# A change to a kernel

A Trainium2 kernel in raw Bass. Each change is traced through the code before it is run; then its result is given, and at the end why.

## The inputs

From the reference program:

~~~python
D_MODEL = 2048
BATCH = 1
SEQ = 256
DEPTH = 2
DEC_BATCH = 8
DEC_SEQ = 4
PAST_LEN = 2048
PAGE_SIZE = 128
MIX_WIDTH = D_MODEL
SWA_WIDTH = MIX_WIDTH // 2
RET_WIDTH = MIX_WIDTH - SWA_WIDTH
SWA_HEADS = 8
SWA_KV_HEADS = 2
SWA_HEAD_DIM = SWA_WIDTH // SWA_HEADS
WINDOW = 128
BLOCK = WINDOW
RET_HEADS = 4
RET_KEY_DIM = RET_WIDTH // RET_HEADS
RET_VAL_DIM = RET_WIDTH // RET_HEADS
RET_CHUNK = 128
ROPE_BASE = 10000.0
N_BUCKETS = 32
MAX_DISTANCE = 128
EPS = 1e-6
_FF_RAW = -(-8 * D_MODEL // 3)
D_FF = -(-_FF_RAW // 256) * 256
_SEG = (SWA_HEADS * SWA_HEAD_DIM, SWA_KV_HEADS * SWA_HEAD_DIM, SWA_KV_HEADS * SWA_HEAD_DIM,
        RET_HEADS * RET_KEY_DIM, RET_HEADS * RET_KEY_DIM, RET_HEADS * RET_VAL_DIM, RET_WIDTH)
IN_COLS = sum(_SEG)
SPLITS = tuple(int(s) for s in np.cumsum(_SEG)[:-1])
kernel_name = "hymba_swa_sink_retention_decode_step"
_drawn_inputs = setup_inputs
def setup_inputs(seed: int = 0) -> dict:
    key = jax.random.key(seed)
    ks = jax.random.split(key, 16)
    f32 = jnp.float32
    kv_shape = (DEPTH, DEC_BATCH, WINDOW, SWA_KV_HEADS, SWA_HEAD_DIM)
    return {
        "x_prompt": jax.random.normal(ks[0], (BATCH, SEQ, D_MODEL), f32),
        "x_sample": jax.random.normal(ks[1], (DEC_BATCH, DEC_SEQ, D_MODEL), f32),
        "cache_k_win": jax.random.normal(ks[2], kv_shape, f32),
        "cache_v_win": jax.random.normal(ks[3], kv_shape, f32),
        "state_ret": 0.5 * jax.random.normal(ks[4], (DEPTH, DEC_BATCH, RET_HEADS, RET_KEY_DIM, RET_VAL_DIM), f32),
        "rel_bias": 0.5 * jax.random.normal(ks[5], (N_BUCKETS, SWA_HEADS), f32),
        "w_in": jax.random.normal(ks[6], (DEPTH, D_MODEL, IN_COLS), f32) * D_MODEL ** -0.5,
        "sinks": 0.5 * jax.random.normal(ks[7], (DEPTH, SWA_HEADS), f32),
        "w_o": jax.random.normal(ks[8], (DEPTH, MIX_WIDTH, D_MODEL), f32) * MIX_WIDTH ** -0.5,
        "norm_mix": 1.0 + 0.05 * jax.random.normal(ks[9], (DEPTH, D_MODEL), f32),
        "norm_ffn": 1.0 + 0.05 * jax.random.normal(ks[10], (DEPTH, D_MODEL), f32),
        "w_gate_up": jax.random.normal(ks[11], (DEPTH, D_MODEL, 2 * D_FF), f32) * D_MODEL ** -0.5,
        "w_down": jax.random.normal(ks[12], (DEPTH, D_FF, D_MODEL), f32) * D_FF ** -0.5,
        "norm_final": 1.0 + 0.05 * jax.random.normal(ks[13], (D_MODEL,), f32),
    }
def setup_inputs(seed=0):
    import zlib
    import numpy as np
    out = dict(_drawn_inputs(seed))
    spreads = {}
    factors = {'sinks': 6.715}
    for name, (base, spread) in spreads.items():
        noise = np.random.default_rng([zlib.crc32(name.encode()), seed]).standard_normal(out[name].shape)
        drawn = base * np.exp(spread * noise) if base else spread * noise
        out[name] = __import__('jax').numpy.asarray(drawn.astype(out[name].dtype))
    for name, factor in factors.items():
        out[name] = (out[name] * factor).astype(out[name].dtype)
    return out
~~~

## The kernel

This version passes the check below. Parts that the changes do not touch are left out, as marked.

~~~python
from contextlib import ExitStack
import concourse.bass as bass
from concourse import mybir
F32 = mybir.dt.float32
F32R = mybir.dt.float32r
ACT = mybir.ActivationFunctionType
ALU = mybir.AluOpType
AX = mybir.AxisListType
P = 128
D_MODEL = 2048
DEPTH = 2
NP = 256
DB = 8
DT = 4
NS = DB * DT
T = NP + NS
KT = D_MODEL // P
D_FF = 5632
FT = D_FF // P
HEADS = 8
KV = 2
WIN = 128
RH = 4
EPS = 1e-6
SCALE = float(P) ** -0.5
KSCALE = float(256) ** -0.5
PAIR = 2 * P
IN_K, IN_V, IN_QR, IN_KR, IN_VR, IN_GR = 1024, 1280, 1536, 2560, 3584, 4608
COPIES = P // NS
R_IN, R_O, R_FFN, R_DOWN = 0, 22, 30, 74
ROUNDS = 98
P_IN, P_O, P_FFN, P_DOWN = 0, 22, 30, 74
PAIRS_PER_ACC = 41
FULL = (4, 4, 4, 4)
DOWN_ROUNDS = (FULL, FULL, (4, 4, 2, 2))
CREDIT = 2
X_PIECES = ((0, 2), (2, 4), (4, 8), (8, 12), (12, 16))
LEAD = 3
GLEAD = 6
OWN = 4
XLEN = 3 * P
TABLES = {}
# ... lines 43 to 48 left out
TABLE_COLS = _at
FIRST_COLS = TABLES["cos"][0]
BANK_USES = {
# ... lines 52 to 59 left out
BANK_OF = {n: b for uses in BANK_USES.values() for n, b in uses}
def _count(part, bank):
    return sum(1 for _, b in BANK_USES[part] if b == bank)
def use_number(name, layer, group=0):
    bank = BANK_OF[name]
    part = next(k for k, uses in BANK_USES.items() if name in dict(uses))
    names = [n for n, b in BANK_USES[part] if b == bank]
    pre, grp, post = (_count(k, bank) for k in ("pre", "group", "post"))
    at = layer * (pre + RH * grp + post) + names.index(name)
    if part == "group":
        return at + group * grp + pre
    if part == "post":
        return at + pre + RH * grp
    return at
def hybrid_trunk(nc, xT, cache_kT, cache_k, cache_v, state, rel_bias, w_in, sinks, sinksT, w_o, gainsT, w_gate_up,
                 w_down, tables, onehot, yT, new_kp, new_vp, new_rp, new_ks, new_vs, new_rs):
    bias_line = nc.dram_tensor("bias_line", (HEADS, XLEN), F32)
    bias_rows = nc.dram_tensor("bias_rows", (HEADS, P, XLEN), F32)
    with ExitStack() as ctx:
        def sb(name, shape, dt=F32):
            return ctx.enter_context(nc.sbuf_tensor(name, shape, dt))
        def sem(name):
            return ctx.enter_context(nc.semaphore(name))
        x_res = sb("x_res", [P, KT, T])
        xg_hi = sb("xg_hi", [P, KT, T], F32R)
        xg_lo = sb("xg_lo", [P, KT, T], F32R)
# ... lines 86 to 89 left out
        gains = sb("gains", [P, 2 * DEPTH + 1, KT])
# ... lines 91 to 95 left out
        pair_tmp = sb("pair_tmp", [P, 2, T])
# ... lines 97 to 103 left out
        scratch0 = nc.sbuf_base
        hid_hi = sb("hid_hi", [P, FT - KT, T], F32R)
        hid_lo = sb("hid_lo", [P, FT - KT, T], F32R)
        scratch_end = nc.sbuf_base
        at = [scratch0]
        def over(name, shape, dt=F32):
            size = 4
            for n in shape[1:]:
                size *= n
            t = nc.alloc_sbuf_tensor_at(name, shape, dt, offset=at[0])
            at[0] += (size + 31) // 32 * 32
            assert at[0] <= scratch_end, (name, at[0] - scratch_end)
            return t
        qT = over("qT", [P, HEADS, T])
        biasT = over("biasT", [P, 2, NP])
        kcT = over("kcT", [P, 4, P])
        vc = over("vc", [P, 2, PAIR])
        state_o = nc.alloc_sbuf_tensor_at("state_o", [P, PAIR], F32, offset=at[0])
        samp_o = nc.alloc_sbuf_tensor_at("samp_o", [P, P], F32, offset=at[0])
        samp_p = over("samp_p", [P, P + NS])
        samp_pT = over("samp_pT", [P, P])
# ... lines 125 to 129 left out
        rot_tmp = over("rot_tmp", [P, 2, T])
        k_copies = nc.alloc_sbuf_tensor_at("k_copies", [P, 2, P], F32, offset=at[0])
        v_copies = nc.alloc_sbuf_tensor_at("v_copies", [P, 2, P], F32, offset=at[0] + 2 * P * 4)
        gate = over("gate", [P, 2, T])
        kr_tok = over("kr_tok", [P, 2, PAIR])
        vr_tok = over("vr_tok", [P, 2, PAIR])
        k_stack = over("k_stack", [P, PAIR], F32R)
        v_stack = over("v_stack", [P, PAIR], F32R)
        pT = nc.alloc_sbuf_tensor_at("pT", [P, NP + P], F32, offset=at[0])
        ret_sT = over("ret_sT", [P, NP + P + NS])
        cos_std = over("cos_std", [P, T])
        sin_std = over("sin_std", [P, T])
        k_own = nc.alloc_sbuf_tensor_at("k_own", [P, OWN, PAIR], F32R, offset=at[0])
        q_head = over("q_head", [P, 2, NP])
        at[0] += (OWN * PAIR - 2 * NP) * 4
        q_own = nc.alloc_sbuf_tensor_at("q_own", [P, 2, DB * (NS + DT)], F32, offset=at[0])
        probs = [over(f"probs{h}", [P, NP + P]) for h in range(2)]
        stats = over("stats", [P, 24])
        setup_squares = nc.alloc_sbuf_tensor_at("setup_squares", [P, KT, T], F32, offset=scratch0)
        setup_xg = nc.alloc_sbuf_tensor_at("setup_xg", [P, KT // 2, T], F32, offset=scratch0 + KT * T * 4)
        setup_hot = nc.alloc_sbuf_tensor_at("setup_hot", [33, XLEN + HEADS + DEPTH], F32, offset=at[0])
        setup_rows = nc.alloc_sbuf_tensor_at("setup_rows", [HEADS, XLEN + DEPTH], F32, offset=at[0] + 2048)
        st = over("st", [P, 2 * DB, PAIR])
        ps = ctx.enter_context(nc.psum_tensor("ps", [P, 8, 512], F32))
        acc = [ps[:, 0:2, 0:T], ps[:, 2:4, 0:T]]
        def bank(name, cols, parts=P, c0=0, p0=0):
            return ps[p0:p0 + parts, BANK_OF[name], c0:c0 + cols]
        def table(name, parts=P):
            a, b = TABLES[name]
            return cst[0:parts, a:b]
        def samp_heads(kv):
            rows = bank("samp_oT", 64, P, 64 * kv).rearrange("p (x n) -> p x n", n=16)
            return rows[:, 0:4:3, :].rearrange("p b (h t) -> p b h t", h=4)
        ident, ones, eps, cos, sin = (table(n) for n in ("ident", "ones", "eps", "cos", "sin"))
        def over_pair(ap):
            return ap.unsqueeze(1).to_broadcast([P, 2, ap.shape[1]])
        setup_consts = sem("setup_consts")
        consts_loaded = sem("consts_loaded")
        gains_loaded = sem("gains_loaded")
        x_loaded = [sem(f"x_loaded{i}") for i in range(len(X_PIECES))]
        raw_loaded = [sem(f"raw_loaded{s}") for s in range(4)]
        hi_ready = [sem(f"hi_ready{q}") for q in range(4)]
# ... lines 172 to 176 left out
        x_new = sem("x_new")
        xg_hi_ready = sem("xg_hi_ready")
        sq_ready = sem("sq_ready")
        sq_added = sem("sq_added")
        xg_ready = sem("xg_ready")
        qkv_ready = sem("qkv_ready")
        q_staged = sem("q_staged")
# ... lines 184 to 219 left out
        ffn_silu = sem("ffn_silu")
# ... lines 221 to 235 left out
        def multiplied(e, r):
            e.wait_ge(ring_used[3], 2 * r + 3)
        def filled(e, name, layer, group=0):
            e.wait_ge(bank_filled[BANK_OF[name]], use_number(name, layer, group) + 1)
        def free(e, name, layer, group=0):
            e.wait_ge(bank_read[BANK_OF[name]], use_number(name, layer, group) + 1)
        def copied(e, name, layer, group=0):
            e.wait_ge(bank_read[BANK_OF[name]], use_number(name, layer, group) + 2)
        def steady(e):
            e.sem_inc(waited, 1)
        block = ctx.enter_context(nc.Block())
        def load_x(e, i):
            a, b = X_PIECES[i]
            e.dma_start(x_res[:, a:b, :], xT[:, a:b, :]).then_inc(x_loaded[i], 16)
        def piece_of(pair):
            return next(i for i, (a, b) in enumerate(X_PIECES) if a <= 2 * pair < b)
        @block.sync
        def _(sp):
            load_x(sp, 0)
            def load_round(r, w, layer, n, kt0=0, sizes=FULL, chunks=4):
                kt = kt0
                for s in range(chunks):
                    j = 2 * s + 1
                    sp.wait_ge(split_ready[j % 4], 2 * r + j // 4 + 1)
                    block, t = kt // 4, kt % 4
                    src = w[bass.ds(layer, 1), bass.ds(n, 1), block:block + 1, :, t:t + sizes[s], :]
                    sp.dma_start(raw[s][:, 0:sizes[s], :],
                                 src.rearrange("l n b p t c -> p (l n b t) c")).then_inc(raw_loaded[s], 16)
                    kt += sizes[s]
            with sp.Fori(0, DEPTH) as layer:
                r0 = layer * ROUNDS
                for n, col in enumerate((IN_K, IN_V)):
                    load_round(r0 + n, w_in, layer, col // PAIR)
                with sp.Fori(0, 4) as i:
                    load_round(r0 + 2 + i, w_in, layer, i)
                with sp.Fori(0, RH) as g:
                    for n, col in enumerate((IN_QR, IN_KR, IN_VR, IN_GR)):
                        load_round(r0 + 6 + g * 4 + n, w_in, layer, g + col // PAIR)
                with sp.Fori(0, 8) as i:
                    load_round(r0 + R_O + i, w_o, layer, i)
                with sp.Fori(0, FT // 2) as i:
                    load_round(r0 + R_FFN + i * 2, w_gate_up, layer, i)
                    load_round(r0 + R_FFN + i * 2 + 1, w_gate_up, layer, i + FT // 2)
                with sp.Fori(0, 8) as i:
                    for n, sizes in enumerate(DOWN_ROUNDS):
                        load_round(r0 + R_DOWN + i * 3 + n, w_down, layer, i, 16 * n, sizes)
        @block.scalar
        def _(act):
            def split(r, j0, j1, sizes=FULL):
                for j in range(j0, j1):
                    s, q, n = j // 2, j % 4, sizes[j // 2] // 2
                    act.wait_ge(raw_loaded[s], r * 16 + 16)
                    act.wait_ge(ring_used[q], 2 * r + j // 4 + 1)
                    nc.scalar.activation(w_hi[q][:, 0:n, :], raw[s][:, n * (j % 2):n * (j % 2) + n, :],
                                         ACT.Copy).then_inc(hi_ready[q], 1)
            def split_on(r, lead=LEAD, next_lead=None):
                split(r, lead, 8)
                split(r + 1, 0, next_lead or lead)
            def pair_hi(t, norm):
                steady(act)
                for c in range(2):
                    ins = nc.scalar.activation(xg_hi[:, bass.ds(t + c, 1), :], x_res[:, bass.ds(t + c, 1), :],
                                               ACT.Copy, scale=gains[:, norm, bass.ds(t + c, 1)])
                ins.then_inc(xg_hi_ready, 1)
            def pair_squares(t, n):
                act.wait_ge(sq_added, n + 1)
                steady(act)
                nc.scalar.activation(pair_tmp[:], x_res[:, bass.ds(t, 2), :], ACT.Square).then_inc(sq_ready, 1)
            def residual_pair(t, norm, n):
                pair_hi(t, norm)
                pair_squares(t, n)
            def rms(name, layer):
                filled(act, name, layer)
                nc.scalar.activation(rstd[:], bank(name, T), ACT.Sqrt, bias=eps,
                                     scale=1.0 / D_MODEL).then_inc(bank_read[BANK_OF[name]], 1)
            def copy_out(dst, name, cols, parts=P, c0=0, done=True):
                ins = nc.scalar.activation(dst, bank(name, cols, parts, c0), ACT.Copy)
                if done:
                    ins.then_inc(bank_read[BANK_OF[name]], 1)
                return ins
            nc.scalar.preload_act_table(ACT.Square)
            act.dma_start(gains[:], gainsT).then_inc(gains_loaded, 16)
            load_x(act, 1)
            load_x(act, 2)
            act.dma_start(cst[:, 0:FIRST_COLS], tables[:, 0:FIRST_COLS]).then_inc(setup_consts, 16)
            load_x(act, 3)
            load_x(act, 4)
            act.dma_start(cst[:, FIRST_COLS:], tables[:, FIRST_COLS:]).then_inc(consts_loaded, 16)
            act.wait_ge(gains_loaded, 16)
            def first_pair(j):
                act.wait_ge(x_loaded[piece_of(j)], 16)
                if j % 2 == 0:
                    pair_hi(2 * j, 0)
                    return
                own = setup_xg[:, j - 1:j + 1, :]
                for c in range(2):
                    nc.scalar.activation(setup_xg[:, j - 1 + c, :], x_res[:, 2 * j + c, :], ACT.Copy,
                                         scale=gains[:, 0, 2 * j + c:2 * j + c + 1])
                act.drain()
                nc.scalar.activation(xg_hi[:, 2 * j:2 * j + 2, :], own, ACT.Copy).then_inc(xg_hi_ready, 1)
            def first_squares(i):
                part = slice(4 * i, 4 * i + 4)
                nc.scalar.activation(setup_squares[:, part, :], x_res[:, part, :], ACT.Square).then_inc(sq_ready, 2)
            for j in range(8):
                first_pair(j)
                split(0, j, j + 1)
            split(1, 0, 2)
            first_squares(0)
            split(1, 2, 4)
            first_squares(1)
            split(1, 4, 5)
            first_squares(2)
            split(1, 5, 6)
            first_squares(3)
            act.wait_ge(setup_filled, 1)
            nc.scalar.activation(setup_rows[:, 0:XLEN], ps[0:HEADS, 4, 0:XLEN], ACT.Copy).then_inc(bank_read[4], 1)
            nc.scalar.activation(sink_s[:], ps[:, 5, 0:DEPTH], ACT.Copy).then_inc(bank_read[5], 1)
            act.drain().then_inc(rows_ready, 1)
            for layer in range(DEPTH):
                r0 = layer * ROUNDS
# ... lines 356 to 376 left out
                split(r0 + 5, 0, 8)
                split(r0 + 6, 0, GLEAD)
                with act.Fori(0, RH) as g:
                    done = layer * RH + g
                    r = r0 + 6 + g * 4
                    act.wait_ge(qkv_ready, layer * 6 + 6)
                    steady(act)
                    for h in range(2):
                        nc.scalar.activation(q_head[:, h:h + 1, :], qT[:, bass.ds(g + 4 * h, 1), 0:NP], ACT.Copy)
                    for h in range(2):
                        src = qT[:, 4 * h:4 * h + 4, bass.ds(g * 2 * DT + NP, 2 * DT)]
                        ins = nc.scalar.activation(
                            samp_q[:, 32 * h:32 * h + 32].rearrange("p (b h t) -> p b h t", b=2, h=4),
                            src.rearrange("p h (b t) -> p b h t", b=2), ACT.Copy)
                    ins.then_inc(q_staged, 1)
                    split(r, GLEAD, 8)
                    split(r + 1, 0, 1)
                    def exponentials(h):
                        act.wait_ge(negmax_ready, done * 2 + h + 1)
                        s = stats[:, 12 * h:12 * h + 12]
                        nc.scalar.activation(probs[h][:, 0:P], probs[h][:, 0:P], ACT.Exp, bias=s[:, 2:3],
                                             accum_out=s[:, 4:5])
                        nc.scalar.activation(probs[h][:, P:P + NP], probs[h][:, P:P + NP], ACT.Exp,
                                             bias=s[:, 3:4], accum_out=s[:, 5:6])
                        nc.scalar.activation(s[:, 6:8], s[:, 2:4], ACT.Exp,
                                             bias=s[:, 10:11]).then_inc(exp_ready, 1)
                    def normalise(h):
                        act.wait_ge(sum_inverted, done * 2 + h + 1)
                        s = stats[:, 12 * h:12 * h + 12]
                        nc.scalar.activation(probs[h][:, 0:P], probs[h][:, 0:P], ACT.Copy, scale=s[:, 0:1])
                        nc.scalar.activation(probs[h][:, P:P + NP], probs[h][:, P:P + NP], ACT.Copy,
                                             scale=s[:, 1:2]).then_inc(probs_ready, 1)
                    exponentials(0)
                    split(r + 1, 1, 4)
                    normalise(0)
                    exponentials(1)
                    split(r + 1, 4, 6)
                    normalise(1)
                    filled(act, "pT0", layer, g)
                    copy_out(pT[:], "pT0", NP + P)
                    split(r + 1, 6, 7)
                    act.wait_ge(samp_negmax, done + 1)
                    nc.scalar.activation(samp_p[:], samp_p[:], ACT.Exp, bias=stats[:, 21:22],
                                         accum_out=stats[:, 22:23])
                    nc.scalar.activation(stats[:, 23:24], stats[:, 21:22], ACT.Exp,
                                         bias=sink_s[:, bass.ds(layer, 1)]).then_inc(samp_exp, 1)
                    split(r + 1, 7, 8)
                    split(r + 2, 0, 2)
                    def head_hi(h):
                        filled(act, f"pv{h}", layer, g)
                        steady(act)
                        copy_out(cat_hi[:, bass.ds(g + 4 * h, 1), 0:NP], f"pv{h}", NP,
                                 done=False).then_inc(cat_hi_ready, 1)
# ... lines 430 to 444 left out
                    for h in range(2):
                        ins = nc.scalar.activation(
                            cat_hi[:, 4 * h:4 * h + 4, bass.ds(g * 2 * DT + NP, 2 * DT)].rearrange(
                                "p h (b t) -> p b h t", b=2), samp_heads(h), ACT.Copy)
                    ins.then_inc(cat_hi_ready, 1)
                    filled(act, "state_q", layer, g)
# ... lines 451 to 461 left out
                    nc.scalar.activation(k_stack[:], bank("kr_copies", PAIR), ACT.Copy,
                                         scale=table("kdecay_s")[:, bass.ds(g, 1)]).then_inc(k_hi_ready, 1)
                    split(r + 3, 3, 5)
                    filled(act, "vr_tok", layer, g)
                    copy_out(vr_tok[:], "vr_tok", 512)
                    filled(act, "vr_copies", layer, g)
                    nc.scalar.activation(v_stack[:], bank("vr_copies", PAIR), ACT.Copy).then_inc(v_hi_ready, 1)
                    split(r + 3, 5, 7)
                    def own_keys(b0, b1):
                        for b in range(b0, b1):
                            if b >= OWN:
                                filled(act, f"st{b - OWN}", layer, g)
                            nc.scalar.activation(k_own[:, b % OWN, :], k_stack[:].bitcast(F32), ACT.Copy,
                                                 scale=table("own_rows")[:, b:b + 1]).then_inc(own_ready, 1)
                    act.wait_ge(k_stacked, done + 1)
                    own_keys(0, OWN)
# ... lines 478 to 493 left out
                    nc.scalar.activation(rot_tmp[:, 0, :], bank("gnorm", T), ACT.Sqrt, bias=eps,
                                         scale=1.0 / PAIR).then_inc(bank_read[BANK_OF["gnorm"]], 1)
                    act.wait_ge(gate_raw, done + 1)
                    nc.scalar.activation(gate[:], gate[:], ACT.Silu).then_inc(gate_ready, 1)
                    split(r + 4, 4, GLEAD)
                    act.wait_ge(mixed_ready, done + 1)
                    steady(act)
                    nc.scalar.activation(cat_hi[:, bass.ds(g * 2 + HEADS, 2), :], vr[:],
                                         ACT.Copy).then_inc(cat_hi_ready, 1)
                split(r0 + R_O, GLEAD, GLEAD + 1)
                with act.Fori(0, 4) as i:
                    for c in range(2):
                        split_on(r0 + R_O + i * 2 + c, GLEAD + 1)
                        n = layer * 16 + i * 2 + c
                        act.wait_ge(x_new, n + 1)
                        pair_squares(i * 4 + 2 * c, n + 8)
                        pair_hi(i * 4 + 2 * c, layer * 2 + 1)
                split_on(r0 + R_FFN, GLEAD + 1, GLEAD)
                rms("rms_ffn", layer)
                act.wait_ge(mixer_left, layer + 1)
                steady(act)
                nc.scalar.preload_act_table(ACT.Silu)
                def gate_up(i, t_hi, first=False):
                    r = r0 + R_FFN + i * 2
                    n = layer * (FT // 2) + i
                    if not first:
                        split_on(r)
                        split(r + 1, LEAD, 4)
                    act.wait_ge(ffn_gate, n + 1)
                    nc.scalar.activation(pair_tmp[:], pair_tmp[:], ACT.Silu).then_inc(ffn_silu, 1)
                    split(r + 1, GLEAD if first else 4, 8)
                    split(r + 2, 0, LEAD)
                    act.wait_ge(hid_ready32, n + 1)
                    steady(act)
                    nc.scalar.activation(t_hi, pair_tmp[:], ACT.Copy).then_inc(hid_hi_ready, 1)
                gate_up(0, cat_hi[:, 0:2, :], first=True)
                with act.Fori(1, KT // 2) as i:
                    gate_up(i, cat_hi[:, bass.ds(i * 2, 2), :])
                with act.Fori(0, (FT - KT) // 2) as i:
                    gate_up(i + KT // 2, hid_hi[:, bass.ds(i * 2, 2), :])
                split(r0 + R_DOWN, LEAD, LEAD + 1)
                last = layer == DEPTH - 1
                def down_pair(i, c, ends=False):
                    r = r0 + R_DOWN + i * 6 + 3 * c
                    t = i * 4 + 2 * c
                    split(r, LEAD + 1, 8)
                    split(r + 1, 0, 8)
                    split(r + 2, 0, 8, DOWN_ROUNDS[2])
                    if not ends:
                        split(r + 3, 0, LEAD + 1)
                    n = layer * 16 + 8 + i * 2 + c
                    if ends:
                        act.wait_ge(sq_added, n + 8 + 1)
                        for k in range(2):
                            act.wait_ge(x_new, n + 1 + k)
                            nc.scalar.activation(pair_tmp[:, k, :], x_res[:, t + k, :],
                                                 ACT.Square).then_inc(sq_ready, 1)
                    else:
                        act.wait_ge(x_new, n + 1)
                        pair_squares(t, n + 8)
                    if last:
                        act.drain()
                        for k in range(2):
                            ins = nc.scalar.activation(x_res[:, bass.ds(t + k, 1), :], x_res[:, bass.ds(t + k, 1), :],
                                                       ACT.Copy, scale=gains[:, 2 * DEPTH, bass.ds(t + k, 1)])
                        ins.then_inc(xg_hi_ready, 1)
                    else:
                        pair_hi(t, layer * 2 + 2)
                if last:
                    nc.scalar.preload_act_table(ACT.Sqrt)
                with act.Fori(0, 3 if last else 4) as i:
                    for c in range(2):
                        down_pair(i, c)
# ... lines 567 to 570 left out
            for i in range(4):
                act.wait_ge(y_ready, i + 1)
                act.dma_start(yT.rearrange("(t p) n -> p t n", p=P)[:, 4 * i:4 * i + 4, :],
                              x_res[:, 4 * i:4 * i + 4, :]).then_inc(out_stored, 16)
            act.wait_ge(out_stored, 64)
        @block.vector
        def _(dve):
            def split(r, j0, j1, sizes=FULL):
                for j in range(j0, j1):
                    s, q, n = j // 2, j % 4, sizes[j // 2] // 2
                    dve.wait_ge(hi_ready[q], 2 * r + j // 4 + 1)
                    nc.vector.tensor_tensor(w_lo[q][:, 0:n, :], raw[s][:, n * (j % 2):n * (j % 2) + n, :],
                                            w_hi[q][:, 0:n, :].bitcast(F32),
                                            ALU.subtract).then_inc(split_ready[q], 1)
            def split_on(r, lead=LEAD, next_lead=None):
                split(r, lead, 8)
                split(r + 1, 0, next_lead or lead)
            def lo_of_pair(t, norm, n):
                dve.wait_ge(xg_hi_ready, n + 1)
                for c in range(2):
                    ins = nc.vector.scalar_tensor_tensor(
                        xg_lo[:, bass.ds(t + c, 1), :], x_res[:, bass.ds(t + c, 1), :],
                        gains[:, norm, bass.ds(t + c, 1)],
                        xg_hi[:, bass.ds(t + c, 1), :].bitcast(F32), ALU.mult, ALU.subtract)
                ins.then_inc(xg_ready, 1)
            def reciprocal_std(name, layer):
                copied(dve, name, layer)
                nc.vector.reciprocal(rstd[:], rstd[:])
                dve.drain()
            for q in range(4):
                dve.sem_inc(split_ready[q], CREDIT)
            for a in range(2):
                dve.sem_inc(acc_read[a], 1)
            for b in (6, 7):
                dve.sem_inc(bank_read[b], 1)
            dve.sem_inc(group_used, 1)
            nc.vector.memset(setup_hot[32:33, XLEN:XLEN + HEADS], 1.0).then_inc(setup_done, 1)
            dve.wait_ge(gains_loaded, 16)
            for j in range(8):
                if j % 2 == 0:
                    lo_of_pair(2 * j, 0, j)
                else:
                    dve.wait_ge(xg_hi_ready, j + 1)
                    nc.vector.tensor_tensor(xg_lo[:, 2 * j:2 * j + 2, :], setup_xg[:, j - 1:j + 1, :],
                                            xg_hi[:, 2 * j:2 * j + 2, :].bitcast(F32),
                                            ALU.subtract).then_inc(xg_ready, 1)
                split(0, j, j + 1)
            def add_setup_squares(a, b, n):
                dve.drain()
                nc.vector.tensor_tensor(setup_squares[:, a:a + n, :], setup_squares[:, a:a + n, :],
                                        setup_squares[:, b:b + n, :], ALU.add)
            dve.wait_ge(consts_loaded, 16)
            for layer in range(DEPTH):
                r0 = layer * ROUNDS
                def evacuate(dst, a, r):
                    multiplied(dve, r)
                    return nc.vector.tensor_tensor(dst, acc[a], over_pair(rstd[:]), ALU.mult)
                if layer > 0:
                    split(r0, LEAD + 1, 8)
                split(r0 + 1, 0, 3)
                multiplied(dve, r0)
# ... lines 632 to 641 left out
                if layer == 0:
# ... lines 643 to 645 left out
                    nc.vector.tensor_tensor(sq_acc[:], setup_squares[:, 0, :], setup_squares[:, 1, :],
                                            ALU.add).then_inc(sq_added, KT // 2)
                split(r0 + 1, 7, 8)
                split(r0 + 2, 0, 4)
# ... lines 650 to 657 left out
                for n in range(4):
                    split_on(r0 + 2 + n, 6 if n == 0 else LEAD, LEAD)
                    evacuate(qT[:, 2 * n:2 * n + 2, :], n % 2, r0 + 2 + n).then_inc(acc_read[n % 2], 1)
                    dve.drain().then_inc(qkv_ready, 1)
                split(r0 + 6, LEAD, GLEAD)
                with dve.Fori(0, RH) as g:
                    done = layer * RH + g
                    r = r0 + 6 + g * 4
                    def scores(h):
                        filled(dve, f"s{h}", layer, g)
                        if h == 0:
                            dve.wait_ge(group_loaded, done * 48 + 48)
                        s = stats[:, 12 * h:12 * h + 12]
                        nc.vector.tensor_copy(s[:, 10:11], sink_p[:, bass.ds(layer, 1), bass.ds(g + 4 * h, 1)])
                        nc.vector.scalar_tensor_tensor(probs[h][:, 0:P], bank(f"s{h}", P), SCALE,
                                                       biasT[:, h, P:NP], ALU.mult, ALU.add)
                        nc.vector.scalar_tensor_tensor(probs[h][:, P:P + NP], bank(f"s{h}", NP, P, P), SCALE,
                                                       biasT[:, h, :], ALU.mult,
                                                       ALU.add).then_inc(bank_read[BANK_OF[f"s{h}"]], 1)
                        dve.drain()
                        nc.vector.tensor_reduce(s[:, 0:1], probs[h][:, 0:P], AX.X, ALU.max)
                        nc.vector.tensor_reduce(s[:, 1:2], probs[h][:, P:P + NP], AX.X, ALU.max)
                        dve.drain()
                        nc.vector.tensor_scalar(s[:, 2:4], s[:, 0:2], s[:, 10:11], -1.0, ALU.max,
                                                ALU.mult).then_inc(negmax_ready, 1)
                    def invert_sum(h):
                        dve.wait_ge(exp_ready, done * 2 + h + 1)
                        s = stats[:, 12 * h:12 * h + 12]
                        nc.vector.tensor_tensor(s[:, 8:10], s[:, 4:6], s[:, 6:8], ALU.add)
                        dve.drain()
                        nc.vector.reciprocal(s[:, 0:2], s[:, 8:10]).then_inc(sum_inverted, 1)
                    def rotate(x, a, r, scale, r_split):
                        multiplied(dve, r)
                        nc.vector.scalar_tensor_tensor(rot_tmp[:], acc[a], scale, over_pair(cos_std[:]), ALU.mult,
                                                       ALU.mult)
                        nc.vector.scalar_tensor_tensor(pair_tmp[:], acc[a], scale, over_pair(sin_std[:]), ALU.mult,
                                                       ALU.mult).then_inc(acc_read[a], 1)
                        split(r_split, 3, 4)
                        dve.drain()
                        nc.vector.tensor_tensor(x[:, 0, :], rot_tmp[:, 0, :], pair_tmp[:, 1, :], ALU.subtract)
                        nc.vector.tensor_tensor(x[:, 1, :], pair_tmp[:, 0, :], rot_tmp[:, 1, :], ALU.add)
                    def head_lo(h):
                        dve.wait_ge(cat_hi_ready, done * 4 + h + 1)
                        nc.vector.tensor_tensor(cat_lo[:, bass.ds(g + 4 * h, 1), 0:NP], bank(f"pv{h}", NP).unsqueeze(1),
                                                cat_hi[:, bass.ds(g + 4 * h, 1), 0:NP].bitcast(F32),
                                                ALU.subtract).then_inc(bank_read[BANK_OF[f"pv{h}"]], 1)
                    split(r, GLEAD, 7)
                    scores(0)
                    split(r, 7, 8)
                    split(r + 1, 0, 2)
                    scores(1)
                    split(r + 1, 2, 3)
                    invert_sum(0)
                    rotate(q_rot, 0, r, 1.0, r + 1)
                    split(r + 1, 4, 5)
                    invert_sum(1)
                    split(r + 1, 5, 6)
                    filled(dve, "samp_s", layer, g)
                    nc.vector.scalar_tensor_tensor(samp_p[:, 0:P], bank("samp_s", P), SCALE, bias_s[:, 0:P],
                                                   ALU.mult, ALU.add)
                    nc.vector.scalar_tensor_tensor(samp_p[:, P:P + NS], bank("samp_s", NS, P, P), SCALE,
                                                   table("own")[:, bass.ds(g * NS, NS)], ALU.mult,
                                                   ALU.add).then_inc(bank_read[BANK_OF["samp_s"]], 1)
                    dve.drain()
# ... lines 722 to 747 left out
                    def copies(dst, src):
                        return nc.vector.tensor_copy(
                            dst[:].rearrange("p v (c n) -> p v c n", c=COPIES),
                            src[:, :, NP:T].unsqueeze(2).to_broadcast([P, 2, COPIES, NS]))
# ... lines 752 to 792 left out
                    nc.vector.tensor_tensor(v_stack[2 * NS:P, :], bank("vr_copies", PAIR, 2 * NS, 0, 2 * NS),
                                            v_stack[2 * NS:P, :].bitcast(F32),
                                            ALU.subtract).then_inc(bank_read[BANK_OF["vr_copies"]], 1)
                    dve.drain().then_inc(v_stacked, 1)
                    split(r + 3, 5, 7)
                    dve.wait_ge(state_loaded, done * 32 + 32)
                    def update_states(b0, b1):
                        for b in range(b0, b1):
                            filled(dve, f"st{b}", layer, g)
                            s = st[:, 2 * b:2 * b + 2, :]
                            ins = nc.vector.scalar_tensor_tensor(
                                s, s, table("gammaC")[:, bass.ds(g, 1)],
                                bank(f"st{b}", 512).rearrange("p (k n) -> p k n", k=2), ALU.mult,
                                ALU.add)
                            ins.then_inc(bank_read[BANK_OF[f"st{b}"]], 1)
# ... lines 808 to 829 left out
                    nc.vector.tensor_tensor(vr[:], vr[:], gate[:], ALU.mult).then_inc(mixed_ready, 1)
                    split(r + 4, 5, GLEAD)
                    dve.wait_ge(cat_hi_ready, done * 4 + 4)
                    nc.vector.tensor_tensor(cat_lo[:, bass.ds(g * 2 + HEADS, 2), :], vr[:],
                                            cat_hi[:, bass.ds(g * 2 + HEADS, 2), :].bitcast(F32),
                                            ALU.subtract).then_inc(cat_ready, 1)
                def add_last_to_residual(a, r, t):
                    multiplied(dve, r)
                    for k in range(2):
                        nc.vector.tensor_tensor(x_res[:, t + k, :], acc[a][:, k, :], x_res[:, t + k, :], ALU.add)
                        dve.drain().then_inc(x_new, 1)
                def add_to_residual(a, r, i, c):
                    multiplied(dve, r)
                    xs = x_res[:, bass.ds(i * 4 + 2 * c, 2), :]
                    nc.vector.tensor_tensor(xs, acc[a], xs, ALU.add).then_inc(acc_read[a], 1)
                    dve.drain().then_inc(x_new, 1)
                split(r0 + R_O, GLEAD, GLEAD + 1)
                with dve.Fori(0, 4) as i:
                    for c in range(2):
                        split_on(r0 + R_O + i * 2 + c, GLEAD + 1, GLEAD)
                        add_to_residual(c, r0 + R_O + i * 2 + c, i, c)
                        split(r0 + R_O + i * 2 + c + 1, GLEAD, GLEAD + 1)
                        lo_of_pair(i * 4 + 2 * c, layer * 2 + 1, layer * 16 + i * 2 + c + 8)
                split_on(r0 + R_FFN, GLEAD + 1, GLEAD)
                reciprocal_std("rms_ffn", layer)
                def gate_up(i, t_hi, t_lo, first=False):
                    r = r0 + R_FFN + i * 2
                    n = layer * (FT // 2) + i
                    if not first:
                        split_on(r)
                    evacuate(pair_tmp[:], 0, r).then_inc(acc_read[0], 1)
                    dve.drain().then_inc(ffn_gate, 1)
                    split(r + 1, GLEAD if first else 3, 6)
                    dve.wait_ge(ffn_silu, n + 1)
                    nc.vector.tensor_tensor(pair_tmp[:], pair_tmp[:], over_pair(rstd[:]), ALU.mult)
                    split(r + 1, 6, 8)
                    split(r + 2, 0, 3)
                    multiplied(dve, r + 1)
                    nc.vector.tensor_tensor(pair_tmp[:], acc[1], pair_tmp[:], ALU.mult).then_inc(acc_read[1], 1)
                    dve.drain().then_inc(hid_ready32, 1)
                    dve.wait_ge(hid_hi_ready, n + 1)
                    nc.vector.tensor_tensor(t_lo, pair_tmp[:], t_hi.bitcast(F32), ALU.subtract).then_inc(hid_ready, 1)
                gate_up(0, cat_hi[:, 0:2, :], cat_lo[:, 0:2, :], first=True)
                with dve.Fori(1, KT // 2) as i:
                    gate_up(i, cat_hi[:, bass.ds(i * 2, 2), :], cat_lo[:, bass.ds(i * 2, 2), :])
                with dve.Fori(0, (FT - KT) // 2) as i:
                    gate_up(i + KT // 2, hid_hi[:, bass.ds(i * 2, 2), :], hid_lo[:, bass.ds(i * 2, 2), :])
                split(r0 + R_DOWN, LEAD, LEAD + 1)
                last = layer == DEPTH - 1
                def down_pair(i, c, ends=False):
                    r = r0 + R_DOWN + i * 6 + 3 * c
# ... lines 881 to 883 left out
                    if ends:
                        add_last_to_residual(c, r + 2, i * 4 + 2 * c)
                        return
                    split(r + 3, 0, LEAD)
                    add_to_residual(c, r + 2, i, c)
                    split(r + 3, LEAD, LEAD + 1)
                    if not last:
                        lo_of_pair(i * 4 + 2 * c, layer * 2 + 2, layer * 16 + 8 + i * 2 + c + 8)
                with dve.Fori(0, 3 if last else 4) as i:
                    for c in range(2):
                        down_pair(i, c)
# ... lines 895 to 897 left out
            reciprocal_std("rms_mix", DEPTH)
            dve.wait_ge(xg_hi_ready, DEPTH * 16 + 8)
            for i in range(4):
                y = x_res[:, 4 * i:4 * i + 4, :]
                nc.vector.tensor_tensor(y, y, rstd[:].unsqueeze(1).to_broadcast([P, 4, T]),
                                        ALU.mult).then_inc(y_ready, 1)
        @block.tensor
        def _(pe):
            def products(r, a, x_hi, x_lo, kt0=0, kt_x=0, j0=0, j1=8, sizes=FULL, kts=KT, ready=None):
                for j in range(j0, j1):
                    s, q, n = j // 2, j % 4, sizes[j // 2] // 2
# ... lines 909 to 926 left out
            def acc_free(a, layer, pair):
                pe.wait_ge(acc_read[a], layer * PAIRS_PER_ACC + pair + 1)
            def sum_partitions(name, layer, parts, group=0):
                free(pe, name, layer, group)
                for n, x in enumerate(parts):
                    ins = nc.tensor.matmul(bank(name, T), ones, x, start=(n == 0), stop=(n == len(parts) - 1))
                ins.then_inc(bank_filled[BANK_OF[name]], 1)
# ... lines 934 to 936 left out
            for layer in range(DEPTH):
                r0 = layer * ROUNDS
                def in_pair(r, a, n, j0=0, j1=8, first=False):
                    def ready(k0, size):
                        pe.wait_ge(xg_ready, layer * 16 + (k0 + size) // 2)
                    if j0 == 0:
                        acc_free(a, layer, n)
                    products(r, a, xg_hi, xg_lo, j0=j0, j1=j1, ready=ready if first else None)
# ... lines 945 to 983 left out
                    def fill(name):
                        free(pe, name, layer, g)
                    def is_filled(ins, name):
                        ins.then_inc(bank_filled[BANK_OF[name]], 1)
                    def scores(h):
                        fill(f"s{h}")
                        nc.tensor.matmul(bank(f"s{h}", P), q_head[:, h, 0:P], kT[:, h, 0:P], start=True, stop=True)
                        is_filled(nc.tensor.matmul(bank(f"s{h}", NP, P, P), q_head[:, h, P:NP], kT[:, h, 0:NP],
                                                   start=True, stop=True), f"s{h}")
                    def transpose_probs(h):
                        pe.wait_ge(probs_ready, done * 2 + h + 1)
                        fill(f"pT{h}")
                        for b in range(3):
                            ins = nc.tensor.transpose(bank(f"pT{h}", P, P, P * b), probs[h][:, P * b:P * b + P], ident)
                        is_filled(ins, f"pT{h}")
                    def values(h):
                        copied(pe, f"pT{h}", layer, g)
                        fill(f"pv{h}")
                        v = [v_tok[:, b, P * h:P * h + P] for b in range(2)]
                        nc.tensor.matmul(bank(f"pv{h}", P), v[0], pT[:, 0:P], start=True, stop=True)
                        nc.tensor.matmul(bank(f"pv{h}", P, P, P), v[0], pT[:, P:NP], start=True, stop=False)
                        is_filled(nc.tensor.matmul(bank(f"pv{h}", P, P, P), v[1], pT[:, NP:NP + P], start=False,
                                                   stop=True), f"pv{h}")
# ... lines 1007 to 1119 left out
                    def keys_times_values(b0, b1):
                        for b in range(b0, b1):
                            pe.wait_ge(own_ready, done * DB + b + 1)
                            fill(f"st{b}")
                            for d in range(2):
                                ins = nc.tensor.matmul(bank(f"st{b}", PAIR, P, PAIR * d),
                                                       k_own[:, b % OWN, P * d:P * d + P], v_stack[:], start=True,
                                                       stop=True)
                            is_filled(ins, f"st{b}")
# ... lines 1129 to 1142 left out
                def cat_wait(k0, size):
                    if k0 + size == KT:
                        pe.wait_ge(cat_ready, layer * RH + RH)
# ... lines 1146 to 1153 left out
                def ffn_ready(k0, size):
                    pe.wait_ge(xg_ready, layer * 16 + 8 + (k0 + size) // 2)
                acc_free(0, layer, P_FFN // 2)
                products(r0 + R_FFN, 0, xg_hi, xg_lo, ready=ffn_ready)
# ... lines 1158 to 1166 left out
                def hid_wait(k0, size):
                    pe.wait_ge(hid_ready, layer * (FT // 2) + (k0 + size + 1) // 2)
# ... lines 1169 to 1186 left out
            def add_squares(n):
                pool.wait_ge(sq_ready, n + 1)
                nc.gpsimd.tensor_tensor(sq_acc[:], sq_acc[:], pair_tmp[:, 0, :], ALU.add)
                pool.drain()
                nc.gpsimd.tensor_tensor(sq_acc[:], sq_acc[:], pair_tmp[:, 1, :], ALU.add)
                pool.drain().then_inc(sq_added, 1)
# ... lines 1193 to 1207 left out
            def shifted(head, col, dims):
                return bass.AP(bias_rows, head * (P * XLEN) + (P - 1 + col), dims)
# ... lines 1210 to 1240 left out
                def load_group(g):
                    pool.wait_ge(group_used, layer * RH + g + 1)
                    steady(pool)
                    pool.dma_start(biasT[:], shifted(g, 0, [[XLEN - 1, P], [4 * P * XLEN, 2], [1, NP]])
                                   ).then_inc(group_loaded, 16)
                    pool.dma_start(kcT[:], cache_kT[bass.ds(layer, 1), bass.ds(g, 1)].rearrange(
                        "l g d b k w -> d (l g b k) w")).then_inc(group_loaded, 16)
                    pool.dma_start(vc[:], cache_v[bass.ds(layer, 1), bass.ds(g * 2, 2)].rearrange(
                        "l b w k d -> w (l b) (k d)")).then_inc(group_loaded, 16)
                def move_states(g, last=False):
                    done = layer * RH + g
                    def head_rows(states, k):
                        return states[bass.ds(layer, 1), :, bass.ds(g, 1), P * k:P * k + P, :].rearrange(
                            "l b r p v -> p (l b r) v")
# ... lines 1255 to 1297 left out
def shape_tables():
# ... lines 1299 to 1301 left out
    def put(name, value, parts=P):
        a, b = TABLES[name]
        cst[0:parts, a:b] = np.asarray(value, np.float64).reshape(-1, b - a) if np.ndim(value) else value
# ... lines 1305 to 1312 left out
    pos = np.concatenate([np.arange(NP), np.tile(2048 + np.arange(DT), DB)]).astype(f)
# ... lines 1314 to 1347 left out
def blocked(w):
    import numpy as np
    depth, rows, cols = w.shape
    return np.asarray(w).reshape(depth, rows // 512, 4, P, cols // PAIR, PAIR).transpose(0, 4, 1, 3, 2, 5)
def kernel(x_prompt, x_sample, cache_k_win, cache_v_win, state_ret, rel_bias, w_in, sinks, w_o, norm_mix,
# ... lines 1353 to 1358 left out
    gains = np.stack([g for l in range(DEPTH) for g in (np.asarray(norm_mix)[l], np.asarray(norm_ffn)[l])]
                     + [np.asarray(norm_final)])
# ... lines 1361 to 1374 left out
    aps = [nc.dram_tensor(k, v.shape, mybir.dt.from_np(v.dtype), kind="ExternalInput").ap() for k, v in ins.items()]
    aps += [nc.dram_tensor(k, shape, F32, kind="ExternalOutput").ap() for k, shape in outs.items()]
# ... lines 1377 to 1382 left out
~~~

## The check

Each version is built for the chip and then run in the instruction-level simulator with its race detector on. The run must end, and the outputs must be finite and agree with the reference within bounds. A version can fail by a data race, a semaphore race, a deadlock, NaN or inf, wrong values, a read of memory that it has not written, or a refusal by the build. The simulator fills memory that was never written with NaN and refuses most reads of bytes that still belong to an earlier tile.

## Change 1, to the kernel above

~~~diff
--- before.py
+++ after.py
@@ -146,7 +146,6 @@
         probs = [over(f"probs{h}", [P, NP + P]) for h in range(2)]
         stats = over("stats", [P, 24])
         setup_squares = nc.alloc_sbuf_tensor_at("setup_squares", [P, KT, T], F32, offset=scratch0)
-        setup_xg = nc.alloc_sbuf_tensor_at("setup_xg", [P, KT // 2, T], F32, offset=scratch0 + KT * T * 4)
         setup_hot = nc.alloc_sbuf_tensor_at("setup_hot", [33, XLEN + HEADS + DEPTH], F32, offset=at[0])
         setup_rows = nc.alloc_sbuf_tensor_at("setup_rows", [HEADS, XLEN + DEPTH], F32, offset=at[0] + 2048)
         st = over("st", [P, 2 * DB, PAIR])
@@ -251,7 +250,6 @@
             return next(i for i, (a, b) in enumerate(X_PIECES) if a <= 2 * pair < b)
         @block.sync
         def _(sp):
-            load_x(sp, 0)
             def load_round(r, w, layer, n, kt0=0, sizes=FULL, chunks=4):
                 kt = kt0
                 for s in range(chunks):
@@ -315,6 +313,7 @@
                 return ins
             nc.scalar.preload_act_table(ACT.Square)
             act.dma_start(gains[:], gainsT).then_inc(gains_loaded, 16)
+            load_x(act, 0)
             load_x(act, 1)
             load_x(act, 2)
             act.dma_start(cst[:, 0:FIRST_COLS], tables[:, 0:FIRST_COLS]).then_inc(setup_consts, 16)
@@ -322,22 +321,12 @@
             load_x(act, 4)
             act.dma_start(cst[:, FIRST_COLS:], tables[:, FIRST_COLS:]).then_inc(consts_loaded, 16)
             act.wait_ge(gains_loaded, 16)
-            def first_pair(j):
-                act.wait_ge(x_loaded[piece_of(j)], 16)
-                if j % 2 == 0:
-                    pair_hi(2 * j, 0)
-                    return
-                own = setup_xg[:, j - 1:j + 1, :]
-                for c in range(2):
-                    nc.scalar.activation(setup_xg[:, j - 1 + c, :], x_res[:, 2 * j + c, :], ACT.Copy,
-                                         scale=gains[:, 0, 2 * j + c:2 * j + c + 1])
-                act.drain()
-                nc.scalar.activation(xg_hi[:, 2 * j:2 * j + 2, :], own, ACT.Copy).then_inc(xg_hi_ready, 1)
             def first_squares(i):
                 part = slice(4 * i, 4 * i + 4)
                 nc.scalar.activation(setup_squares[:, part, :], x_res[:, part, :], ACT.Square).then_inc(sq_ready, 2)
             for j in range(8):
-                first_pair(j)
+                act.wait_ge(x_loaded[piece_of(j)], 16)
+                pair_hi(2 * j, 0)
                 split(0, j, j + 1)
             split(1, 0, 2)
             first_squares(0)
@@ -390,7 +379,7 @@
                             src.rearrange("p h (b t) -> p b h t", b=2), ACT.Copy)
                     ins.then_inc(q_staged, 1)
                     split(r, GLEAD, 8)
-                    split(r + 1, 0, 1)
+                    split(r + 1, 0, 2)
                     def exponentials(h):
                         act.wait_ge(negmax_ready, done * 2 + h + 1)
                         s = stats[:, 12 * h:12 * h + 12]
@@ -407,7 +396,7 @@
                         nc.scalar.activation(probs[h][:, P:P + NP], probs[h][:, P:P + NP], ACT.Copy,
                                              scale=s[:, 1:2]).then_inc(probs_ready, 1)
                     exponentials(0)
-                    split(r + 1, 1, 4)
+                    split(r + 1, 2, 4)
                     normalise(0)
                     exponentials(1)
                     split(r + 1, 4, 6)
@@ -519,9 +508,12 @@
                     if not first:
                         split_on(r)
                         split(r + 1, LEAD, 4)
+                    else:
+                        split(r + 1, GLEAD, 8)
                     act.wait_ge(ffn_gate, n + 1)
                     nc.scalar.activation(pair_tmp[:], pair_tmp[:], ACT.Silu).then_inc(ffn_silu, 1)
-                    split(r + 1, GLEAD if first else 4, 8)
+                    if not first:
+                        split(r + 1, 4, 8)
                     split(r + 2, 0, LEAD)
                     act.wait_ge(hid_ready32, n + 1)
                     steady(act)
@@ -607,13 +599,7 @@
             nc.vector.memset(setup_hot[32:33, XLEN:XLEN + HEADS], 1.0).then_inc(setup_done, 1)
             dve.wait_ge(gains_loaded, 16)
             for j in range(8):
-                if j % 2 == 0:
-                    lo_of_pair(2 * j, 0, j)
-                else:
-                    dve.wait_ge(xg_hi_ready, j + 1)
-                    nc.vector.tensor_tensor(xg_lo[:, 2 * j:2 * j + 2, :], setup_xg[:, j - 1:j + 1, :],
-                                            xg_hi[:, 2 * j:2 * j + 2, :].bitcast(F32),
-                                            ALU.subtract).then_inc(xg_ready, 1)
+                lo_of_pair(2 * j, 0, j)
                 split(0, j, j + 1)
             def add_setup_squares(a, b, n):
                 dve.drain()
@@ -701,9 +687,8 @@
                         nc.vector.tensor_tensor(cat_lo[:, bass.ds(g + 4 * h, 1), 0:NP], bank(f"pv{h}", NP).unsqueeze(1),
                                                 cat_hi[:, bass.ds(g + 4 * h, 1), 0:NP].bitcast(F32),
                                                 ALU.subtract).then_inc(bank_read[BANK_OF[f"pv{h}"]], 1)
-                    split(r, GLEAD, 7)
+                    split(r, GLEAD, 8)
                     scores(0)
-                    split(r, 7, 8)
                     split(r + 1, 0, 2)
                     scores(1)
                     split(r + 1, 2, 3)
@@ -859,10 +844,11 @@
                         split_on(r)
                     evacuate(pair_tmp[:], 0, r).then_inc(acc_read[0], 1)
                     dve.drain().then_inc(ffn_gate, 1)
-                    split(r + 1, GLEAD if first else 3, 6)
+                    split(r + 1, GLEAD if first else 3, 8 if first else 6)
                     dve.wait_ge(ffn_silu, n + 1)
                     nc.vector.tensor_tensor(pair_tmp[:], pair_tmp[:], over_pair(rstd[:]), ALU.mult)
-                    split(r + 1, 6, 8)
+                    if not first:
+                        split(r + 1, 6, 8)
                     split(r + 2, 0, 3)
                     multiplied(dve, r + 1)
                     nc.vector.tensor_tensor(pair_tmp[:], acc[1], pair_tmp[:], ALU.mult).then_inc(acc_read[1], 1)
~~~

### Trace

1. Hunks in order.
   - `setup_xg` allocation removed.
   - `load_x(sp, 0)` removed from the sync queue, and `load_x(act, 0)` added on the scalar queue after the gains load (`x_res[:, 0:2]`, `x_loaded[0]`).
   - ACT setup: `first_pair` becomes the wait on `x_loaded` plus `pair_hi(2 * j, 0)` for all eight j (`xg_hi`, `xg_hi_ready`, `waited`).
   - ACT group loop: `split(r + 1, 0, 1)`/`split(r + 1, 1, 4)` become `(0, 2)`/`(2, 4)`, around `exponentials(0)`.
   - ACT `gate_up(first=True)`: `split(r + 1, GLEAD, 8)` moves before the `ffn_gate` wait.
   - DVE setup: odd j now uses `lo_of_pair` (`x_res`, `gains`, `xg_hi`, `xg_lo`).
   - DVE group loop: chunk 7 of r moves before `scores(0)`.
   - DVE `gate_up(first=True)`: chunks 6 and 7 of r+1 move before the `ffn_silu` wait.

2. Removed buffer. Its printed users were `first_pair` and the odd branch on DVE, and both are gone. `setup_squares` starts at `scratch0` by its own offset, so it does not move. The name was placed with `alloc_sbuf_tensor_at`, not `over`, so `at[0]` does not shift either. No address changes.

3. Load of piece 0. Who waits for it? ACT at j=0: `piece_of(0)` = 0, and `act.wait_ge(x_loaded[0], 16)` is met by one DMA with +16. The DMA is issued before that wait on the same sequencer, so the wait cannot block its own issue. Each piece has its own semaphore, so no other DMA can fill the count. The Trainium skill (DMA: Bandwidth & Descriptors) says the full 16 means all data landed, and allows plain DMAs from ACT. Pieces for j = 0..7 are 0, 1, 2, 2, 3, 3, 4, 4, each loaded before the loop. `load_round` on sync used nothing from x.

4. `pair_hi` on odd j. For j=1 it writes `xg_hi[:, 2:4]` from `x_res[:, 2:4]` scaled by `gains[:, 0, 2..3]`, after `x_loaded[1]` and `gains_loaded`. For j=7 the tiles are 14 and 15, in piece 4. One `xg_hi_ready` increment follows the second tile, so the count stays j+1. Does the removed `act.drain()` guard anything else? It ordered the write of `setup_xg` before the read of `own`; neither exists now. `pair_hi` reads nothing that an ACT instruction has just written. Its `steady(act)` adds four `waited` increments in all; no printed wait reads `waited`.

5. DVE on odd j. `lo_of_pair(2 * j, 0, j)` waits `xg_hi_ready` >= j+1, the same value the removed branch used. It newly reads `x_res` and `gains`. `gains` is covered by `dve.wait_ge(gains_loaded, 16)`. `x_res` was loaded before ACT passed its `x_loaded` wait, and that ACT instruction raised `xg_hi_ready`, so the load is ordered before the read. `first_squares` only reads `x_res`; the first printed DVE write to it is in `add_to_residual`, far later. The second ACT copy carries the increment, and the Trainium skill (PSUM page) gives ScalarE a strict FIFO, so the first copy precedes it. Both hi and lo come from x times gain, as on even j: the arithmetic is the same. `xg_ready` still rises by one per pair.

6. Ring rule for the moved splits. `split` on ACT waits `ring_used[q] >= 2r + j//4 + 1`, and `multiplied` waits `2r + 3` after both uses of slot 3, so the count carries one starting credit. Thus j of a round needs the PE to have consumed the chunk four places earlier. DVE follows through `hi_ready`, so `w_lo[q]` is protected by the same consumption.

7. Group loop, ACT chunk 1 of r+1 before `exponentials(0)`. Take layer 0, g=0: r=6. The new wait is `ring_used[1] >= 2*7 + 1 = 15`, meaning 14 uses, so chunk 5 of round 6 is consumed. Can the PE be held before chunk 5 by something ACT does later? Chunks 0..5 of r were split already: on ACT by `split(r0 + 6, 0, GLEAD)`, on DVE by the last `split_on` before the loop (0..2) and `split(r0 + 6, LEAD, GLEAD)` (3..5). For g=1 (r=10) and g=3 (r=18), `split(r + 4, 4, GLEAD)` and DVE's `split(r + 4, 5, GLEAD)` end at the same place. `q_staged` is also raised before the new wait. The old ACT order had `split(r + 1, 1, 4)` before `normalise(0)`, so chunks 5, 6 and 7 of r had to be consumed without `probs_ready`; `transpose_probs(0)` therefore stands after chunk 7 in PE order. Only `negmax_ready` and `exp_ready` lie between old and new positions. `exp_ready` is waited on by DVE in `invert_sum(0)`, which comes after both `scores`. No printed PE function up to the transposes waits on exponentials. The PE call order itself is left out.

8. DVE chunk 7 before `scores(0)`. It needs `hi_ready[3]` from ACT's `split(r, GLEAD, 8)`, which stands before any exponentials wait. ACT chunk 7 needs PE chunk 3 of r, whose hi and lo halves are both ready from the earlier lead. A cycle would need the PE to place a wait for DVE's read of s0 before chunk 3. `scores(0)` itself waits for its bank's earlier reader, not this one. An s1 sharing s0's bank could wait there, but the bank table and call order are left out, so this remains a small doubt rather than a finding. After the move, DVE runs `scores(0)`, `split(r + 1, 0, 2)`, `scores(1)`: ACT now supplies chunk 1 sooner. Counts per slot are unchanged: 6 and 7, then 0 and 1, then 2.

9. Raw buffers under the moved splits. Chunk 1 of r+1 reads `raw[0]` as chunk 0 does; sync reloads it after `split_ready[1] >= 2(r+1) + 1`, which is 2 credits plus chunk 1 of r. That chunk is long done. DVE's earlier chunk 7 only releases `raw[3]` sooner, after its read.

10. `gate_up(0, first)`. Layer 0: r=30. ACT had split 31's chunks 0..5 in `split_on(r0 + R_FFN, 7, 6)`. Chunks 6 and 7 of 31 need PE chunks 2 and 3 of 31. Does the PE need `ffn_silu` for them? The accumulator is `acc[1]`, whose last reader is the odd `add_to_residual`, before `reciprocal_std` on DVE. `hid_ready` is needed only for the down product. The rms sum, if it stands between the two products, is already passed by ACT's `rms("rms_ffn", layer)`, and `mixer_left` is already waited for. DVE has lo chunks 0..5 of 31 from its own `split_on`. So the PE advances and ACT reaches `ffn_gate`. DVE raises `ffn_gate` before its chunks 6 and 7, so the two engines do not wait on each other.

11. Totals in that function. First: ACT 6, 7, then r+2 0..2; DVE 6, 7, then r+2 0..2. Not first: ACT 3, then 4..7; DVE 3..5, then 6, 7. Nothing is doubled or dropped. `pair_tmp` still passes DVE to ACT by `ffn_gate` and back by `ffn_silu`; the moved splits touch only `raw`, `w_hi` and `w_lo`.

12. Weighing. No printed line yields a race, a stale read or a count change. The riskiest new wait is ACT's chunk 1 of r+1 ahead of `exponentials(0)`; it closes because chunks through 5 of r are split in the lead and the old `split(r + 1, 1, 4)` before `normalise(0)` already demanded their consumption without `probs_ready`. The leftover doubt is a deadlock through the unprinted PE order. The forecast is that the version passes.

Verdict before the run: it passes the check (chance of passing: 93 in 100).

### Result

The version failed with a data race.

~~~text
RaceCondition: Single-core race (core 0)
READ(pair_tmp) without proper synchronization with prior op WRITE(pair_tmp) which is DVE instruction #567, but this READ is only synchronized with DVE instructions through #566.
Prior Instruction I-4135 : DVE TensorTensor wait:S[ffn_silu]>=1 out=[dt.float32@pair_tmp_set:[[576, 128], [1, 576]]] in=[dt.float32@pair_tmp_set:[[576, 128], [1, 576]], dt.float32@rstd_set:[[288, 128], [0, 2], [1, 288]]] op=AluOpType.mult 
Current Instruction I-4143 : DVE TensorTensor wait:S[ring_used3]>=65 out=[dt.float32@pair_tmp_set:[[576, 128], [1, 576]]] in=[dt.float32@ps_set+1024:[[4096, 128], [512, 2], [1, 288]], dt.float32@pair_tmp_set:[[576, 128], [1, 576]]] op=AluOpType.mult  update:S[acc_read1]++1
~~~

## Trying a fix

The read belongs to the current instruction I-4143, DVE's multiply of `acc[1]` by `pair_tmp` in `gate_up(0, first=True)`; its wait 65 on ring_used3 is 2*31 + 3, from `multiplied(dve, r + 1)` in layer 0. The write is I-4135, DVE #567, the multiply by `rstd` that waits `ffn_silu` >= 1. Queue order does not settle a DVE write for a later DVE read. Before, chunk 7 of round 31 was split after #567, and the PE use that raised ring_used3 needed that chunk's `split_ready`, so 65 also proved #567. The bound `8 if first else 6` moves the chunk ahead, so 65 proves only #566. `split(r + 2, 0, 3)` raises increments that this wait does not need. A drain after #567 supplies the order and keeps the early splits; moving chunk 7 back would undo the change.

~~~diff
--- before.py
+++ after.py
@@ -848,5 +848,7 @@
                     dve.wait_ge(ffn_silu, n + 1)
                     nc.vector.tensor_tensor(pair_tmp[:], pair_tmp[:], over_pair(rstd[:]), ALU.mult)
-                    if not first:
+                    if first:
+                        dve.drain()
+                    else:
                         split(r + 1, 6, 8)
                     split(r + 2, 0, 3)
~~~

The drain completes the `rstd` multiply before the `acc[1]` multiply, in both layers. It changes no semaphore count or memory, and waits only for DVE's own work. Other iterations still split chunk 7 after their multiply. In the group loop chunk 7 also moved ahead of `scores(0)`, but there the results are settled by its drains and by `negmax_ready` and `exp_ready`. The left-out PE order, and a second race that this one hid, are the remaining risks, and they look small. Chance of passing: 90 in 100.

The patched version passed the check.

The run confirms that the drain closes the reported race and that no second one was hidden; the patched version was not run on a chip. The patch supplies the missing order and keeps every early split. That the PE's use of chunk 7 waits for its `split_ready` rests on left-out lines, though the message bears it out. The sentence that moving chunk 7 back would undo the change says too much: that would take back one move of one DVE split and leave every other hunk, chunk 6 included, as it is.

## Why change 1 failed

The rule comes from the message and the Trainium skill's VectorE page: same-engine program order does not make a read-after-write safe. No drain stood between the two multiplies before the change either. What protected them was `split(r + 1, 6, 8)` behind the write, whose completion came back to DVE through the PE and `multiplied(dve, r + 1)`.

On a chip (not run), that page measured that one intervening DVE op removes the staleness, and three intervene here. The measured patterns differ, but they point to an objection by the checker only.

The trace in hindsight. The gap opens at step 11: "`pair_tmp` still passes DVE to ACT by `ffn_gate` and back by `ffn_silu`; the moved splits touch only `raw`, `w_hi` and `w_lo`." The words hold for the handoffs and the buffers, but the step stops there, as if a split mattered only for the buffers it names. Listing what lies between DVE's write of `pair_tmp` and DVE's read of it, and asking which DVE instruction feeds the last wait there, would have shown the gap.

Step 10 checked those moved chunks for deadlock only, and step 12's "No printed line yields a race" is false for the same reason.

Step 9 holds as far as it goes: `2(r+1) + 1` on `split_ready[1]`, which is 2 credits plus chunk 1 of r, admits the load of round r+1 into `raw[0]`. Overwriting its chunk 1 needs `2(r+2) + 1`, which is 2 credits plus chunk 1 of r+1, so that read is guarded too.

To carry over. When an instruction that feeds another engine is moved ahead of a same-engine write, recompute which instruction the later returning wait proves complete. If it is now one before the write, and nothing else between the write and the read covers the write, the same-engine read needs a drain or wait that does, to pass this check.
